# A change to a kernel

A Trainium2 kernel in Tile for eight cores. Each change is traced through the code before it is run; then its result is given, and at the end why.

## The inputs

From the reference program:

~~~python
D_MODEL = 1024
BATCH = 1
SEQ = 512
DEPTH = 1
D_MIX = D_MODEL
ATT_WIDTH = D_MIX // 2
HGRN_WIDTH = D_MIX - ATT_WIDTH
ATT_HEADS = 4
ATT_VDIM = ATT_WIDTH // ATT_HEADS
ATT_QKDIM = ATT_VDIM // 2
HGRN_HEADS = 4
HGRN_VDIM = HGRN_WIDTH // HGRN_HEADS
HGRN_EXPAND = 128
HGRN_FDIM = HGRN_HEADS * HGRN_EXPAND
N_GROUPS = 4
EXPERTS_PER_GROUP = 8
TOP_K = 2
D_EXPERT = 512
ROPE_THETA = 10000.0
NORM_EPS = 1e-6
SUBLN_EPS = 1e-5
Q_BLOCK = 128
CHUNK = 64
IN_COLS = 3 * ATT_WIDTH + 3 * HGRN_FDIM + 2 * HGRN_WIDTH
kernel_name = 'hymba_diffattn_hgrn2_hmoe_encoder'
_drawn_inputs = setup_float32
def setup_float32(seed: int = 0) -> dict:
    key = jax.random.key(0)
    ks = jax.random.split(key, 20)
    f32 = jnp.float32
    nrm = lambda k, shp, s: jax.random.normal(k, shp, f32) * s
    L, D, G, E, F = DEPTH, D_MODEL, N_GROUPS, EXPERTS_PER_GROUP, D_EXPERT
    return {
        'x': nrm(ks[0], (BATCH, SEQ, D), 1.0),
        'w_in': nrm(ks[1], (L, D, IN_COLS), D ** -0.5),
        'w_out': nrm(ks[2], (L, D_MIX, D), D_MIX ** -0.5),
        'g_mix': 1.0 + nrm(ks[3], (L, D), 0.02),
        'lam_params': nrm(ks[4], (L, 4, ATT_QKDIM), 0.1),
        'subln_g': 1.0 + nrm(ks[5], (L, ATT_VDIM), 0.02),
        'hgrn_gnorm_g': 1.0 + nrm(ks[6], (L, HGRN_VDIM), 0.02),
        'hgrn_lb': nrm(ks[7], (2, L + 1, HGRN_FDIM), 0.1),
        'g_ffn': 1.0 + nrm(ks[8], (L, D), 0.02),
        'w_gr': nrm(ks[9], (L, D, G), D ** -0.5),
        'b_gr': nrm(ks[10], (L, G), 0.01),
        'w_er': nrm(ks[11], (L, G, D, E), D ** -0.5),
        'b_er': nrm(ks[12], (L, G, E), 0.01),
        'w_gate': nrm(ks[13], (L, G, E, D, F), D ** -0.5),
        'w_up': nrm(ks[14], (L, G, E, D, F), D ** -0.5),
        'w_down': nrm(ks[15], (L, G, E, F, D), F ** -0.5),
        'g_final': 1.0 + nrm(ks[16], (D,), 0.02),
    }
def setup_float32(seed=0):
    import zlib
    import numpy as np
    out = dict(_drawn_inputs(seed))
    spreads = {}
    factors = {'lam_params': 91.472,
     'subln_g': 8.564,
     'hgrn_gnorm_g': 12.247,
     'hgrn_lb': 6.718,
     'b_gr': 24.059,
     'b_er': 19.931,
     'g_final': 23.401,
     'g_ffn': 5.352}
    for name, (base, spread) in spreads.items():
        noise = np.random.default_rng([zlib.crc32(name.encode()), seed]).standard_normal(out[name].shape)
        drawn = base * np.exp(spread * noise) if base else spread * noise
        out[name] = __import__('jax').numpy.asarray(drawn.astype(out[name].dtype))
    for name, factor in factors.items():
        out[name] = (out[name] * factor).astype(out[name].dtype)
    return out
def setup_inputs():
    return {k: jnp.asarray(v).astype(jnp.bfloat16) for k, v in setup_float32(0).items()}
~~~

## The kernel

This version passes the check below. Parts that the changes do not touch are left out, as marked.

~~~python
import numpy as np
import ml_dtypes
import concourse.bass as bass
from concourse import mybir
F32 = mybir.dt.float32
BF = mybir.dt.bfloat16
I32 = mybir.dt.int32
OP = mybir.AluOpType
AF = mybir.ActivationFunctionType
AX = mybir.AxisListType
ALL = [list(range(8))]
LAMBDA_INIT = 0.8 - 0.6
# ... lines 13 to 19 left out
def host_tables():
    T, half = 512, 32
    eye = np.eye(128, dtype=np.float32)
    flip = eye[::-1].copy()
    ji = np.stack([eye, flip])
    perm = np.zeros((128, 128), np.float32)
# ... lines 26 to 31 left out
    rows = np.arange(128) % 32
    cos = np.cos(ang).T[rows].astype(np.float32)
    sin = np.sin(ang).T[rows].astype(np.float32)
    cs = np.stack([cos, sin], axis=1)
# ... lines 36 to 56 stand in the diff
    out = outs[0]
    tabs = host_tables()
    D = {k: nc.inline_tensor(np.ascontiguousarray(v), name="tab_" + k) for k, v in tabs.items()}
# ... lines 60 to 62 left out
    pid = nc.partition_id()
    head = pid // 2
    dr = pid % 2
    with (
        tc.tile_pool(name="wts", bufs=1) as wp,
        tc.tile_pool(name="keep", bufs=1) as kp,
        tc.tile_pool(name="ps", bufs=8, space=bass.MemoryType.PSUM) as pp,
    ):
# ... lines 71 to 77 stand in the diff
            return pp.tile([128, n], dt, tag="b", name="bank")
        ji16 = kp.tile([128, 128], BF, name="ji16")
        ji32 = kp.tile([128, 130], F32, name="ji32")
        gmix = kp.tile([128, 8], BF, name="gmix")
        gmixf = kp.tile([128, 8], F32, name="gmixf")
        load = nc.sync.dma_start
        load(out=gmix[:], in_=ins["g_mix"][0].rearrange("(k p) -> p k", p=128))
# ... lines 85 to 91 left out
        load(out=win[:, :, HF:HF + 128], in_=wv[:, :, bass.ds(dr * 512 + head * 128 + 2048, 128)])
        load(out=win[:, :, HQ:HQ + 128], in_=wv[:, :, bass.ds(head * 128 + 1536, 128)])
        load(out=ji32[:], in_=D["ji32"][bass.ds(dr, 1)].rearrange("o p f -> (o p) f"))
        f32c = kp.tile([128, 256], F32, name="f32c")
        load(out=f32c[:], in_=D["f32c"][:, :])
# ... lines 97 to 103 stand in the diff
        load(out=lbt[:], in_=lbv[bass.ds(head * 128, 128), bass.ds(dr, 1), :].rearrange("c o l -> c (o l)"))
        load(out=win[:, :, VH:VH + 128], in_=wv[:, :, bass.ds(head * 128 + 1024, 128)])
# ... lines 106 to 115 stand in the diff
            load(out=xo2[64 * h:64 * h + 32, :], in_=xov[h, bass.ds(pid, 1), 0:2].rearrange("s i j f -> (s i) j f"))
            load(out=xo2[64 * h + 32:64 * h + 64, :], in_=xov[h, bass.ds(7 - pid, 1), 2:4].rearrange("s i j f -> (s i) j f"))
        small = kp.tile([128, 1 + 1 + 8], BF, name="small")
        load(out=small[:, 0:1], in_=ins["subln_g"][0].rearrange("(p o) -> p o", o=1))
        load(out=small[:, 1:2], in_=ins["hgrn_gnorm_g"][0].rearrange("(p o) -> p o", o=1))
        load(out=small[:, 2:10], in_=ins["g_ffn"][0].rearrange("(k p) -> p k", p=128))
        wr = kp.tile([128, 8, 36], BF, name="wr")
        load(out=wr[:, :, 0:4], in_=ins["w_gr"][0].rearrange("(k p) g -> p k g", p=128))
        for g in range(4):
# ... lines 125 to 131 stand in the diff
        br = kp.tile([64, 36], BF, name="br")
        load(out=br[:, 0:4], in_=ins["b_gr"][0:1, :].to_broadcast([64, 4]))
# ... lines 134 to 150 stand in the diff
                load_gu(wu, "w_up", g)
        def after(a, b):
            tc.add_manual_dep(a.ins, b.ins.name, mybir.DependencyInfo(mybir.DependencyClass.NoSync, mybir.DependencyReason.DATA), reason="order")
        class InOrder:
            def __init__(self, eng):
                self.eng, self.last = eng, None
            def __getattr__(self, name):
                def call(*a, **k):
                    r = getattr(self.eng, name)(*a, **k)
                    if self.last is not None:
                        after(r, self.last)
                    self.last = r
                    return r
# ... lines 164 to 169 stand in the diff
        E.pool.memset(eps[:], 1e-6)
        eps6 = eps[:, 0:1]
        hot = kp.tile([128, 512], BF, name="hot")
        E.pool.memset(hot[:], 0.0)
        onef = kp.tile([128, 128], F32, name="onef")
        E.pool.memset(onef[:], 1.0)
        oneb = kp.tile([128, 128], BF, name="oneb")
        E.pool.memset(oneb[:], 1.0)
        def warm(n):
            ps = bank()
            for _ in range(n):
                E.pe.matmul(ps[:], hot[:, 0:128], hot[:], start=True, stop=True)
        snd = kp.tile([128, 8, 128], F32, name="snd")
# ... lines 183 to 189 stand in the diff
            act.activation(dst, src, AF.Ln, bias=eps_ap, scale=scale)
            act.activation(dst, dst, AF.Exp, scale=-0.5)
        def sigmoid(dst, src, act=None):
            act = act or E.act
            act.activation(dst, src, AF.Exp, scale=-1.0)
            act.activation(dst, dst, AF.Ln, bias=1.0)
            act.activation(dst, dst, AF.Exp, scale=-1.0)
        def ft(name, w=512, dt=F32, tag=None):
            if tag:
                return fp.tile([128, w], dt, name=name, tag=tag, bufs=1)
            return fp.tile([128, w], dt, name=name)
# ... lines 201 to 240 left out
        for k in range(8):
            if k == 5:
                E.pe.matmul(rbp[:], onef[:], dg[:], start=True, stop=True)
# ... lines 244 to 250 stand in the diff
        E.dve.tensor_scalar(lbf[:, 0:1], lbf[:, 0:1], 1.0, None, OP.add)
        E.dve.reciprocal(lbf[:, 1:2], lbf[:, 0:1])
        E.dve.tensor_scalar(lbf[:, 2:3], lbf[:, 1:2], -1.0, 1.0, OP.mult, OP.add)
# ... lines 254 to 262 left out
        def proj_vi(i):
            ps = pvi[i] = bank()
            for k in range(8):
                for j, src in enumerate((xh, xl)):
# ... lines 267 to 287 stand in the diff
        E.dve.tensor_scalar(nb[:], b[:, 127:512:128], -1.0, None, OP.mult)
        w01 = [fp.tile([128, 512], F32, name=f"w01{i}", tag="dl", bufs=2) for i in range(2)]
        E.act.activation(w01[0][:, 0:256], b[:, 0:256], AF.Exp, bias=b[:, 255:256], scale=-1.0)
# ... lines 291 to 309 left out
        def xw_k(lv, w):
            xws.append(fp.tile([128, 512], F32, name=f"xw{lv}"))
# ... lines 312 to 343 left out
        delta(3)
        xoT = kp.tile([128, 8, 64], BF, name="xoT")
        pxo = bank(BF)
# ... lines 347 to 354 stand in the diff
            ps = psc[i] = bank()
            E.pe.matmul(ps[:], sa[:, i * 128:(i + 1) * 128], sb[:], start=True, stop=False)
            E.pe.matmul(ps[:], sa[0:64, i * 128:(i + 1) * 128], kl[:], start=False, stop=True)
# ... lines 358 to 363 left out
            E.dve.tensor_scalar(dia[:, i, :], identf, mx[:, 8 + i:9 + i], None, OP.mult)
        E.act.activation(dls[2][:], dls[2][:], AF.Exp)
        evac_vi(1)
# ... lines 367 to 373 stand in the diff
        xw_q(2, dls[2])
        score(0)
        score(1)
# ... lines 377 to 394 left out
        pl = bank()
        E.dve.memset(pl[:], 0.0)
        xw_k(4, dls[4])
# ... lines 398 to 406 stand in the diff
        pa1 = bank()
        for n in range(2):
            E.pe.matmul(pa1[:, n * 128:(n + 1) * 128], xws[1][:, 256 * n:256 * n + 128], xws[1][:, 256 * n + 128:256 * n + 256], start=True, stop=True)
# ... lines 410 to 423 left out
        E.pool.tensor_copy(smf[:], small[:])
        gwf = kp.tile([128, 8, 36], F32, name="gwf")
        gwr = kp.tile([128, 8, 2, 36], BF, name="gwr")
# ... lines 427 to 445 stand in the diff
        E.dve.tensor_tensor(lpf[:], lamp[:, 0::2, :], lamp[:, 1::2, :], OP.mult)
        E.dve.tensor_reduce(lam[:, 0:2], lpf[:], AX.X, OP.add)
# ... lines 448 to 453 left out
        def p_t(j):
            ps = bank()
# ... lines 456 to 468 left out
        with tc.collective(replica_groups=ALL, shared_outs=[w2a[:]], sems=1) as cc:
            (rs,) = cc.sems
            inc = cc.remote_dma_broadcast_einops(w2a[:], w2s[:], remote_sem=rs, repeat="R p f -> S p R f")
            cc.wait_inc(rs, inc, acquire=[w2a[:]])
# ... lines 473 to 498 left out
        ps = bank()
# ... lines 500 to 506 left out
        with tc.collective(replica_groups=ALL, shared_outs=[rcv[:]], sems=1) as cc:
            (rs,) = cc.sems
            inc = cc.remote_dma_broadcast_einops(rcv[:], snd[:], remote_sem=rs, rearrange="R p S f -> S p R f")
            cc.wait_inc(rs, inc, acquire=[rcv[:]])
        lx = kp.tile([64, 36], F32, name="lx")
        ps = bank()
# ... lines 513 to 516 left out
        ps = bank()
# ... lines 518 to 521 left out
        zg = kp.tile([128, 4, 64], F32, name="zg")
        gate = kp.tile([128, 4, 64], F32, name="gate")
# ... lines 524 to 526 left out
        late = tc.tile_pool(name="late", bufs=1, reuse_waits="tile")
        lp = late.__enter__()
        wd = lp.tile([128, 4, 4, 1024], BF, name="wd")
        hn_all = lp.tile([128, 4, 1024], BF, name="hn_all")
        cb_all = lp.tile([128, 4, 32], F32, name="cb_all")
        def load_wd(g, src):
            nc.gpsimd.tensor_copy(wd[0:1, g, 0, 0:2], src)
            load(out=wd[:, g], in_=ins["w_down"][0, g, 0].rearrange("(k p) f -> p k f", p=128))
        tok = tc.tile_pool(name="tok", bufs=1)
# ... lines 536 to 616 stand in the diff
                s1, s2 = cc.sems
                i1 = sum(cc.remote_dma_broadcast_einops(hn_all[:, :, 512 * h:512 * h + 512], hnt[64 * h:64 * h + 64, :], remote_sem=s1, repeat=HNP, sizes=dict(i=4)) for h in range(2))
                i2 = cc.remote_dma_broadcast_einops(cb_all[:], cbf, remote_sem=s2, repeat="R (i j) f -> S (R j) i f", sizes=dict(i=4))
                cc.wait_inc(s1, i1, acquire=[hn_all[:]])
                cc.wait_inc(s2, i2, acquire=[cb_all[:]])
            for g in range(4):
# ... lines 623 to 729 stand in the diff
                    row = 128 * i + 16 * (7 - r)
                    (nc.scalar if r % 2 else nc.sync).dma_start(out=out[0, row:row + 16, :], in_=oa[16 * r:16 * r + 16, i])
        late.__exit__(None, None, None)
~~~

## The check

Each version is built for the chip and then run in the instruction-level simulator with its race detector on. The run must end, and the outputs must be finite and agree with the reference within bounds. A version can fail by a data race, a semaphore race, a deadlock, NaN or inf, wrong values, a read of memory that it has not written, or a refusal by the build. The simulator fills memory that was never written with NaN and refuses most reads of bytes that still belong to an earlier tile. Tile gives a tile its slot at its first write; tiles of one tag take their slots in the order in which the code first writes them, while other ready work may be reordered; a deadlock over slots is found when the kernel is built.

## Change 1, to the kernel above

~~~diff
--- before.py
+++ after.py
@@ -36,21 +36,36 @@
     cs = np.stack([cs, cs[:, :, ::-1]])
     s = np.arange(128)[:, None]
     t = np.arange(128)[None, :]
-    m16 = ((s // 16 == t // 16) & (s <= t)).astype(np.int32)
+    m16 = ((s // 16 == t // 16) & (s <= t)).astype(np.uint8)
     m16 = np.tile(m16, (1, 4))
     tri = (s < t).astype(np.float32)
-    iota1 = np.tile(np.arange(1, 129, dtype=np.float32), (128, 1))
-    sel = np.zeros((128, 4, 64), np.float32)
-    for i in range(4):
+    slot = 1024 * (np.arange(256) // 64) + np.arange(256) % 64 + 1.0
+    slot2 = np.arange(128) % 64 + 1.0
+    x7 = np.concatenate([np.arange(7), 64.0 * (np.arange(7) + 1)])
+    slots = np.tile(np.concatenate([slot, slot2, x7]).astype(np.float32), (128, 1))
+    sel = np.zeros((128, 2, 32), np.float32)
+    for i in range(2):
         for p in range(128):
             sel[p, i, 16 * i + p % 16] = 1.0
+    cone = np.ones((128, 128), np.float32)
+    cid = np.zeros((128, 4), np.float32)
+    cid[0] = 1024.0 * np.arange(4)
+    cid[1] = 1.0
+    permh = np.zeros((128, 128), np.float32)
+    for th in range(2):
+        for h in range(2):
+            for t in range(32):
+                permh[64 * h + 32 * th + t, 64 * th + 32 * h + t] = 1.0
+    pair = np.tile(np.eye(64, dtype=np.float32), (2, 2))
+    pair32 = np.zeros((128, 64), np.float32)
+    pair32[:64] = np.tile(np.eye(32, dtype=np.float32), (2, 2))
     fl = np.zeros((2, 128, 2), np.float32)
     fl[0, :, 0] = 1.0
     fl[1, :, 1] = 1.0
-    bfc = np.concatenate([tri, iota1, eye, sel.reshape(128, 256)], axis=1).astype(ml_dtypes.bfloat16)
+    bfc = np.concatenate([tri, cone, eye, sel.reshape(128, 64), cid], axis=1).astype(ml_dtypes.bfloat16)
     return dict(
         ji16=ji.astype(ml_dtypes.bfloat16), ji32=np.concatenate([ji, fl], axis=2), cs=np.ascontiguousarray(cs),
-        pair=np.tile(np.eye(64, dtype=np.float32), (2, 2)), f32c=np.concatenate([eye, perm], axis=1), m16=m16, bfc=bfc,
+        pair=np.concatenate([pair, permh, pair32, slots], axis=1), f32c=np.concatenate([eye, perm], axis=1), m16=m16, bfc=bfc,
     )
 def kernel(tc, ins, outs):
     nc = tc.nc
@@ -71,7 +86,7 @@
         fp = tc.tile_pool(name="front", bufs=1)
         fpc = fp
         fp = fp.__enter__()
-        xt = fp.tile([128, 4, 1024], BF, name="xt")
+        xt = fp.tile([128, 4, 1024], BF, name="xt", tag="xt", bufs=1)
         win = fp.tile([128, 8, 640], BF, name="win")
         def bank(dt=F32):
             n = 512 if dt == F32 else 1024
@@ -97,7 +112,7 @@
         identf, perm = f32c[:, 0:128], f32c[:, 128:256]
         load(out=win[:, :, QK:QK + 64], in_=wv[:, :, bass.ds(head * 128 + dr * 64, 64)])
         load(out=win[:, :, QK + 64:QK + 128], in_=wv[:, :, bass.ds(head * 128 + dr * 64 + 512, 64)])
-        pairt = kp.tile([128, 128], F32, name="pairt")
+        pairt = kp.tile([128, 718], F32, name="pairt")
         load(out=pairt[:], in_=D["pair"][:, :])
         lbt = kp.tile([128, 2], BF, name="lbt")
         lbv = ins["hgrn_lb"][:].rearrange("d l c -> c d l")
@@ -106,10 +121,11 @@
         load(out=win[:, :, VH + 128:VH + 256], in_=wv[:, :, bass.ds(head * 128 + 3072, 128)])
         cs = fp.tile([128, 2, 512], F32, name="cs")
         load(out=cs[:], in_=D["cs"][bass.ds(dr, 1)].rearrange("o p a f -> (o p) a f"))
-        bfc = kp.tile([128, 640], BF, name="bfc")
+        bfc = kp.tile([128, 452], BF, name="bfc")
         load(out=bfc[:], in_=D["bfc"][:, :])
-        tri, iota1, identb = bfc[:, 0:128], bfc[:, 128:256], bfc[:, 256:384]
-        sel = bfc[:, 384:640].rearrange("p (i f) -> p i f", i=4)
+        tri, identb = bfc[:, 0:128], bfc[:, 256:384]
+        cone, cid = bfc[0:2, 128:256], bfc[0:2, 448:452]
+        sel = bfc[:, 384:448].rearrange("p (i f) -> p i f", i=2)
         xo2 = kp.tile([128, 512], BF, name="xo2")
         xov = x.rearrange("(i s j) (h f) -> h s i j f", i=4, s=8, h=2)
         for h in range(2):
@@ -125,7 +141,7 @@
             load(out=wr[:, :, 4 + 8 * g:12 + 8 * g], in_=ins["w_er"][0, g].rearrange("(k p) e -> p k e", p=128))
         wrow = fp.tile([128, 1024], BF, name="wrow")
         load(out=wrow[:], in_=w_out[bass.ds(pid * 128, 128), :])
-        m16 = fp.tile([128, 512], I32, name="m16")
+        m16 = fp.tile([128, 512], mybir.dt.uint8, name="m16")
         load(out=m16[:], in_=D["m16"][:, :])
         whg = wp.tile([128, 8, 512], BF, name="whg")
         load(out=whg[:], in_=wv[:, :, 3584:4096])
@@ -134,17 +150,17 @@
         load(out=br[:, 4:36], in_=ins["b_er"][0:1].rearrange("o g e -> o (g e)").to_broadcast([64, 32]))
         lamp = kp.tile([128, 4, 64], BF, name="lamp")
         load(out=lamp[:], in_=ins["lam_params"][0:1].to_broadcast([128, 4, 64]))
-        gfin = kp.tile([128, 512], BF, name="gfin")
+        gfin = kp.tile([64, 512], BF, name="gfin")
         gffb = kp.tile([128, 512], BF, name="gffb")
         for h in range(2):
             load(out=gffb[64 * h:64 * h + 64, :], in_=ins["g_ffn"][0:1, 512 * h:512 * h + 512].to_broadcast([64, 512]))
-            load(out=gfin[64 * h:64 * h + 64, :], in_=ins["g_final"][512 * h:512 * h + 512].unsqueeze(0).to_broadcast([64, 512]))
+            load(out=gfin[32 * h:32 * h + 32, :], in_=ins["g_final"][512 * h:512 * h + 512].unsqueeze(0).to_broadcast([32, 512]))
         wo = wp.tile([128, 8, 1024], BF, name="wo")
         load(out=wo[:], in_=w_out.rearrange("(k p) c -> p k c", p=128))
-        wg = [wp.tile([128, 8, 512], BF, name=f"wg{g}") for g in range(3)]
-        wu = [wp.tile([128, 8, 512], BF, name=f"wu{g}") for g in range(2)]
+        wg = wp.tile([128, 4, 8, 512], BF, name="wg")
+        wu = wp.tile([128, 4, 8, 512], BF, name="wu")
         def load_gu(w, name, g):
-            load(out=w[g][:], in_=ins[name][0, g, 0].rearrange("(k p) f -> p k f", p=128))
+            load(out=w[:, g], in_=ins[name][0, g, 0].rearrange("(k p) f -> p k f", p=128))
         for g in range(3):
             load_gu(wg, "w_gate", g)
             if g < 2:
@@ -164,6 +180,9 @@
                 return call
         class E:
             pe, act, dve, pool = (InOrder(e) for e in (nc.tensor, nc.scalar, nc.vector, nc.gpsimd))
+            def fresh():
+                for e in (E.pe, E.act, E.dve, E.pool):
+                    e.last = None
         LNEXP = "natural_log_exp_and_others"
         nc.scalar.preload_act_table_set(LNEXP)
         eps = kp.tile([128, 1], F32, name="eps")
@@ -183,7 +202,8 @@
         rcv = kp.tile([128, 8, 128], F32, name="rcv")
         h2 = kp.tile([128, 512], F32, name="h2")
         smf = kp.tile([128, 10], F32, name="smf")
-        pair = pairt[:]
+        pair, permh, pair32 = pairt[:, 0:128], pairt[:, 128:256], pairt[0:64, 256:320]
+        slot, slot2, x7 = pairt[:, 320:576], pairt[:, 576:704], pairt[:, 704:718]
         w2a = kp.tile([128, 8, 36], F32, name="w2a")
         def rsqrt(dst, src, scale, eps_ap, act=None):
             act = act or E.act
@@ -244,7 +264,7 @@
             mm_in(pf, HF, k, 1)
         for k in range(8):
             mm_in(pq, HQ, k, 1)
-        rb = ft("rb")
+        rb = ft("rb", tag="rb")
         lbf = fp.tile([128, 4], F32, name="lbf")
         E.dve.tensor_tensor(lbf[:, 0:1], lbt[:, 1:2], lbt[:, 0:1], OP.subtract)
         E.act.activation(lbf[:, 0:1], lbf[:, 0:1], AF.Exp)
@@ -267,21 +287,21 @@
                     E.pe.matmul(ps[:, 0:256], src[:, k, i * 128:(i + 1) * 128], win[:, k, VH:VH + 256], start=(k == 0 and j == 0), stop=(k == 7 and j == 1))
         def evac_vi(i):
             E.act.activation(vi[:, i, :], pvi[i][:, 0:256], AF.Identity, scale=rcol[:, i:i + 1])
-        z = ft("z")
+        z = ft("z", tag="z")
         E.dve.tensor_tensor(z[:], pf[:], rb[:], OP.mult)
         sigmoid(z[:], z[:])
         sg = z
-        ff = ft("ff")
+        ff = ft("ff", tag="ff")
         E.dve.tensor_scalar(ff[:], sg[:], oml, lb, OP.mult, OP.add)
         kk = ft("kk")
         E.pool.tensor_scalar(kk[:], sg[:], noml, oml, OP.mult, OP.add)
         gl = ff
         E.act.activation(gl[:], ff[:], AF.Ln)
-        zq = ft("zq")
+        zq = ft("zq", tag="zq")
         E.dve.tensor_tensor(zq[:], pq[:], rb[:], OP.mult)
         b = ft("b", tag="u0")
         E.dve.tensor_tensor_scan(b[:], gl[:], gl[:], 0.0, OP.add, OP.bypass)
-        sq = ft("sq")
+        sq = ft("sq", tag="sq")
         sigmoid(sq[:], zq[:])
         qq = ft("qq")
         nb = fp.tile([128, 4], F32, name="nb")
@@ -347,8 +367,8 @@
         for k in range(4):
             E.pe.transpose(pxo[:, k * 128:(k + 1) * 128], xo2[:, k * 128:(k + 1) * 128], identb)
         proj_vi(2)
-        pex = fp.tile([128, 4, 512], F32, name="pex")
-        dia = fp.tile([128, 4, 128], F32, name="dia")
+        pex = fp.tile([128, 4, 512], F32, name="pex", tag="xt", bufs=1)
+        dia = fp.tile([128, 4, 128], F32, name="dia", tag="ff", bufs=1)
         mx = fp.tile([128, 12], F32, name="mx")
         psc = {}
         def score(i):
@@ -367,7 +387,7 @@
         E.act.activation(dls[3][:], dls[3][:], AF.Exp)
         E.dve.tensor_scalar(dd[:], dd[:], -80.0, 80.0, OP.max, OP.min)
         dq = dd
-        dk = ft("dk")
+        dk = ft("dk", tag="sq")
         E.act.activation(dk[:], dd[:], AF.Exp, scale=-1.0)
         E.act.activation(dq[:], dd[:], AF.Exp)
         xw_k(2, dls[2])
@@ -398,9 +418,9 @@
         xw_q(4, dls[4])
         diag(2)
         diag(3)
-        a0 = fp.tile([128, 2, 256], F32, name="a0")
+        a0 = fp.tile([128, 2, 256], F32, name="a0", tag="z", bufs=1)
         a1 = fp.tile([128, 2, 128], F32, name="a1")
-        ad = fp.tile([128, 4, 128], F32, name="ad")
+        ad = fp.tile([128, 4, 128], F32, name="ad", tag="zq", bufs=1)
         pa0 = bank()
         for s in range(2):
             E.pe.matmul(pa0[:, s * 256:(s + 1) * 256], xws[0][:, s * 128:(s + 1) * 128], xws[0][:, 256:512], start=True, stop=True)
@@ -427,19 +447,19 @@
         E.pool.tensor_tensor(gwf[:], wr[:], smf[:, 2:10].unsqueeze(2).to_broadcast([128, 8, 36]), OP.mult)
         E.pool.tensor_copy(gwr[:, :, 0], gwf[:])
         E.pool.tensor_tensor(gwr[:, :, 1], gwf[:], gwr[:, :, 0], OP.subtract)
-        wrt = fp.tile([128, 8, 128], BF, name="wrt")
+        wrt = fp.tile([128, 8, 128], BF, name="wrt", tag="rb", bufs=1)
         pwr = bank(BF)
         for k in range(8):
             E.pe.transpose(pwr[:, k * 128:(k + 1) * 128], wrow[:, k * 128:(k + 1) * 128], identb)
         E.act.copy(wrt[:].rearrange("p k t -> p (k t)"), pwr[:])
         xoh = kp.tile([128, 2, 8, 64], BF, name="xoh")
-        xog = ft("xog", tag="u2")
+        xog = ft("xog", tag="sc")
         xogv = xog[:].rearrange("p (k t) -> p k t", k=8)
         E.pool.tensor_tensor(xogv, xoT[:], gmixf[:].unsqueeze(2).to_broadcast([128, 8, 64]), OP.mult)
         E.pool.tensor_copy(xoh[:, 0], xogv)
         E.pool.tensor_tensor(xoh[:, 1], xogv, xoh[:, 0], OP.subtract)
         so = kp.tile([128, 2], F32, name="so")
-        jo = ft("jo", 512, BF)
+        jo = ft("jo", 512, BF, tag="u1")
         E.act.activation(jo[:], xo2[:], AF.Square, accum_out=so[:, 0:1])
         lpf = kp.tile([128, 2, 64], F32, name="lpf")
         lam = kp.tile([128, 4], F32, name="lam")
@@ -536,81 +556,82 @@
         tp_ = tok.__enter__()
         rv = rcv[:].rearrange("p (h c) (k t) -> p h c k t", c=2, k=2)
         ob = tp_.tile([128, 2, 4, 64], F32, name="ob")
-        nc.vector.scalar_tensor_tensor(ob[:, 0], rv[:, :, 1, 0, ::-1], lam[:, 2:3], rv[:, :, 0, 0, :], OP.mult, OP.add)
+        E.dve.scalar_tensor_tensor(ob[:, 0], rv[:, :, 1, 0, ::-1], lam[:, 2:3], rv[:, :, 0, 0, :], OP.mult, OP.add)
         nc.gpsimd.tensor_tensor(ob[:, 1], rv[:, :, 0, 1, :], rv[:, :, 1, 1, ::-1], OP.add)
         for w, g in ((wu, 2), (wg, 3), (wu, 3)):
-            w.append(lp.tile([128, 8, 512], BF, name=f"{'wg' if w is wg else 'wu'}{g}"))
-            nc.gpsimd.tensor_copy(w[g][0:1, 0, 0:2], rcv[0:1, 0, 0:2])
+            nc.gpsimd.tensor_copy(w[0:1, g, 0, 0:2], rcv[0:1, 0, 0:2])
             load_gu(w, "w_gate" if w is wg else "w_up", g)
         if True:
             osq = tp_.tile([128, 2, 256], F32, name="osq")
             cat = tp_.tile([128, 8, 64], F32, name="cat")
             cath = tp_.tile([128, 8, 64], BF, name="cath")
             obf = ob[:].rearrange("p a h t -> p a (h t)")
-            nc.scalar.activation(osq[:, 0, :], obf[:, 0], AF.Square, scale=0.1 ** 0.5)
-            nc.scalar.activation(osq[:, 1, :], obf[:, 1], AF.Square)
-            nc.vector.tensor_tensor(gate[:], zg[:], gate[:], OP.mult)
+            E.act.activation(osq[:, 0, :], obf[:, 0], AF.Square, scale=0.1 ** 0.5)
+            E.act.activation(osq[:, 1, :], obf[:, 1], AF.Square)
+            E.dve.tensor_tensor(gate[:], zg[:], gate[:], OP.mult)
             nc.gpsimd.tensor_tensor(ob[:, 1], ob[:, 1], gate[:], OP.mult)
             warm(8)
             ps = bank()
-            nc.tensor.matmul(ps[:], onef[:], osq[:].rearrange("p a f -> p (a f)"), start=True, stop=True)
+            E.pe.matmul(ps[:], onef[:], osq[:].rearrange("p a f -> p (a f)"), start=True, stop=True)
             ron = tp_.tile([128, 2, 256], F32, name="ron")
             rsqrt(ron[:].rearrange("p a f -> p (a f)"), ps[:], 1.0 / 128, eps6)
             for a, gcol in ((0, gsub[:]), (1, smf[:, 1:2])):
-                nc.vector.scalar_tensor_tensor(cat[:, 4 * a:4 * a + 4].rearrange("p h t -> p (h t)"), obf[:, a], gcol, ron[:, a, :], OP.mult, OP.mult)
-                nc.scalar.copy(cath[:, 4 * a:4 * a + 4], cat[:, 4 * a:4 * a + 4])
+                E.dve.scalar_tensor_tensor(cat[:, 4 * a:4 * a + 4].rearrange("p h t -> p (h t)"), obf[:, a], gcol, ron[:, a, :], OP.mult, OP.mult)
+                E.act.copy(cath[:, 4 * a:4 * a + 4], cat[:, 4 * a:4 * a + 4])
             warm(6)
             ph = bank()
+            E.pe.matmul(ph[:], identb, xo2[:], start=True, stop=False, skip_group_check=True)
             for c in range(8):
                 for hf_ in range(2):
-                    nc.tensor.matmul(ph[64 * hf_:64 * hf_ + 64, :], cath[:, c, :], wo[:, c, hf_ * 512:(hf_ + 1) * 512], start=(c == 0), stop=(c == 7), skip_group_check=True)
+                    E.pe.matmul(ph[64 * hf_:64 * hf_ + 64, :], cath[:, c, :], wo[:, c, hf_ * 512:(hf_ + 1) * 512], start=False, stop=(c == 7), skip_group_check=True)
             pl2 = bank()
             for c in range(8):
-                nc.tensor.matmul(pl2[0:64, 0:36], cat[:, c, :], w2a[:, c, :], start=(c == 0), stop=(c == 7))
+                E.pe.matmul(pl2[0:64, 0:36], cat[:, c, :], w2a[:, c, :], start=(c == 0), stop=(c == 7))
             lraw = tp_.tile([64, 36], F32, name="lraw")
-            nc.vector.tensor_tensor(lraw[:], pl2[0:64, 0:36], lx[:], OP.add)
-            nc.vector.tensor_tensor(h2[:], ph[:], xo2[:], OP.add)
+            E.dve.tensor_tensor(lraw[:], pl2[0:64, 0:36], lx[:], OP.add)
+            E.dve.tensor_copy(h2[:], ph[:])
             st = tp_.tile([128, 2], F32, name="st")
             jh = tp_.tile([128, 512], BF, name="jh")
-            nc.scalar.activation(jh[:], h2[:], AF.Square, accum_out=st[:, 0:1])
+            E.act.activation(jh[:], ph[:], AF.Square, accum_out=st[:, 0:1])
             pc = bank()
-            nc.tensor.matmul(pc[:, 0:1], pair, st[:, 0:1], start=True, stop=True)
+            E.pe.matmul(pc[:, 0:1], pair, st[:, 0:1], start=True, stop=True)
             rhc = st[:, 1:2]
             rsqrt(rhc, pc[:, 0:1], 1.0 / 1024, eps6)
             lg = tp_.tile([64, 36], F32, name="lg")
-            nc.vector.scalar_tensor_tensor(lg[:], lraw[:], st[0:64, 1:2], br[:], OP.mult, OP.add)
+            E.dve.scalar_tensor_tensor(lg[:], lraw[:], st[0:64, 1:2], br[:], OP.mult, OP.add)
             hnt = tp_.tile([128, 512], BF, name="hnt")
-            nc.vector.scalar_tensor_tensor(hnt[:], h2[:], rhc, gffb[:], OP.mult, OP.mult)
+            E.dve.scalar_tensor_tensor(hnt[:], h2[:], rhc, gffb[:], OP.mult, OP.mult)
             warm(20)
+            E.fresh()
             rt = tp_.tile([64, 16], F32, name="rt")
             gm, ngm, gs, pg = rt[:, 0:1], rt[:, 1:2], rt[:, 2:3], rt[:, 3:4]
-            nc.vector.tensor_reduce(gm, lg[:, 0:4], AX.X, OP.max)
-            nc.vector.tensor_scalar(ngm, gm, -1.0, None, OP.mult)
+            E.dve.tensor_reduce(gm, lg[:, 0:4], AX.X, OP.max)
+            E.dve.tensor_scalar(ngm, gm, -1.0, None, OP.mult)
             ge = tp_.tile([64, 4], F32, name="ge")
-            nc.scalar.activation(ge[:], lg[:, 0:4], AF.Exp, bias=ngm, accum_out=gs)
-            nc.vector.reciprocal(pg, gs)
+            E.act.activation(ge[:], lg[:, 0:4], AF.Exp, bias=ngm, accum_out=gs)
+            E.dve.reciprocal(pg, gs)
             goh = tp_.tile([64, 4], F32, name="goh")
-            nc.vector.tensor_scalar(goh[:], lg[:, 0:4], gm, None, OP.is_equal)
+            E.dve.tensor_scalar(goh[:], lg[:, 0:4], gm, None, OP.is_equal)
             es4 = tp_.tile([64, 4, 8], F32, name="es4")
-            nc.vector.tensor_tensor(es4[:], lg[:, 4:36].rearrange("p (g e) -> p g e", g=4), goh[:].unsqueeze(2).to_broadcast([64, 4, 8]), OP.mult)
+            E.dve.tensor_tensor(es4[:], lg[:, 4:36].rearrange("p (g e) -> p g e", g=4), goh[:].unsqueeze(2).to_broadcast([64, 4, 8]), OP.mult)
             es = tp_.tile([64, 8], F32, name="es")
-            nc.vector.tensor_reduce(es[:], es4[:].rearrange("p g e -> p e g"), AX.X, OP.add)
+            E.dve.tensor_reduce(es[:], es4[:].rearrange("p g e -> p e g"), AX.X, OP.add)
             t8 = tp_.tile([64, 8], F32, name="t8")
-            nc.vector.max(t8[:], es[:])
+            E.dve.max(t8[:], es[:])
             dv2, w2, w1 = rt[:, 4:5], rt[:, 5:6], rt[:, 6:7]
-            nc.vector.tensor_tensor(dv2, t8[:, 1:2], t8[:, 0:1], OP.subtract)
-            nc.scalar.activation(w2, dv2, AF.Exp)
-            nc.vector.tensor_scalar(w1, w2, 1.0, None, OP.add)
-            nc.vector.reciprocal(w1, w1)
-            nc.vector.tensor_tensor(w1, w1, pg, OP.mult)
-            nc.vector.tensor_tensor(w2, w2, w1, OP.mult)
+            E.dve.tensor_tensor(dv2, t8[:, 1:2], t8[:, 0:1], OP.subtract)
+            E.act.activation(w2, dv2, AF.Exp)
+            E.dve.tensor_scalar(w1, w2, 1.0, None, OP.add)
+            E.dve.reciprocal(w1, w1)
+            E.dve.tensor_tensor(w1, w1, pg, OP.mult)
+            E.dve.tensor_tensor(w2, w2, w1, OP.mult)
             o1 = tp_.tile([64, 8], F32, name="o1")
             o2 = tp_.tile([64, 8], F32, name="o2")
-            nc.vector.tensor_scalar(o1[:], es[:], t8[:, 0:1], w1, OP.is_equal, OP.mult)
-            nc.vector.tensor_scalar(o2[:], es[:], t8[:, 1:2], w2, OP.is_equal, OP.mult)
-            nc.vector.tensor_tensor(o1[:], o1[:], o2[:], OP.add)
+            E.dve.tensor_scalar(o1[:], es[:], t8[:, 0:1], w1, OP.is_equal, OP.mult)
+            E.dve.tensor_scalar(o2[:], es[:], t8[:, 1:2], w2, OP.is_equal, OP.mult)
+            E.dve.tensor_tensor(o1[:], o1[:], o2[:], OP.add)
             cb = tp_.tile([64, 4, 8], F32, name="cb")
-            nc.vector.tensor_tensor(cb[:], o1[:].unsqueeze(1).to_broadcast([64, 4, 8]), goh[:].unsqueeze(2).to_broadcast([64, 4, 8]), OP.mult)
+            E.dve.tensor_tensor(cb[:], o1[:].unsqueeze(1).to_broadcast([64, 4, 8]), goh[:].unsqueeze(2).to_broadcast([64, 4, 8]), OP.mult)
             cbf = cb[:].rearrange("p g e -> p (g e)")
             HNP = "R (i j) f -> S (R j) i f"
             with tc.collective(replica_groups=ALL, shared_outs=[hn_all[:], cb_all[:]], sems=2) as cc:
@@ -623,107 +644,216 @@
                 load_wd(g, hn_all[0:1, 0, 0:2])
         tok.__exit__(None, None, None)
         with tc.tile_pool(name="moe", bufs=1) as mp, tc.tile_pool(name="moe2", bufs=2) as mp2:
-            we = mp.tile([128, 4, 4], F32, name="we")
+            nm = E.dve
             cbv = cb_all[:].rearrange("p i (g e) -> p i g e", g=4)
-            nc.vector.tensor_copy(we[:], cbv[:, :, :, bass.ds(pid, 1)].rearrange("p i g o -> p i (g o)"))
-            web = mp.tile([128, 4, 4], BF, name="web")
-            nc.vector.tensor_copy(web[:], we[:])
+            mine = cbv[:, :, :, bass.ds(pid, 1)].rearrange("p i g o -> p i (g o)")
             msk = mp.tile([128, 4, 4], BF, name="msk")
-            nc.vector.tensor_scalar(msk[:], we[:], 0.0, None, OP.is_gt)
+            nm.tensor_scalar(msk[:], mine, 0.0, None, OP.is_gt)
             pps = bank()
             for i in range(4):
+                o = pps[:, 4 * i:4 * i + 4]
+                E.pe.matmul(o, cone, cid, start=True, stop=False)
                 for s in range(i + 1):
-                    nc.tensor.matmul(pps[:, 4 * i:4 * i + 4], oneb[:] if s < i else tri, msk[:, s, :], start=(s == 0), stop=(s == i))
-            pos = mp.tile([128, 4, 4], F32, name="pos")
-            nc.vector.scalar_tensor_tensor(pos[:], pps[:, 0:16].rearrange("p (i g) -> p i g", i=4), 1.0, msk[:], OP.add, OP.mult)
-            P = mp.tile([128, 4, 4, 128], BF, name="P")
+                    E.pe.matmul(o, oneb[:] if s < i else tri, msk[:, s, :], start=False, stop=(s == i))
             for i in range(4):
-                for g in range(4):
-                    nc.vector.tensor_scalar(P[:, i, g, :], iota1, pos[:, i, g:g + 1], None, OP.is_equal)
-            xg = mp.tile([128, 8, 4, 128], BF, name="xg", tag="s8a")
+                E.pe.matmul(pps[:, 16:20], oneb[:], msk[:, i, :], start=(i == 0), stop=(i == 3))
+            k4 = mp.tile([128, 4, 4], F32, name="k4")
+            key = mp.tile([128, 4], F32, name="key")
+            nm.tensor_tensor(k4[:], pps[:, 0:16].rearrange("p (i g) -> p i g", i=4), msk[:], OP.mult)
+            nm.tensor_reduce(key[:], k4[:], AX.X, OP.add)
+            P = mp.tile([128, 4, 256], BF, name="P")
+            for i in range(4):
+                nm.tensor_scalar(P[:, i, :], slot, key[:, i:i + 1], None, OP.is_equal)
+            x28 = mp.tile([128, 4, 7], F32, name="x28")
+            ext = mp.tile([128, 4], F32, name="ext")
+            cum = mp.tile([128, 4], F32, name="cum")
+            l28 = mp.tile([128, 7, 4], F32, name="l28")
+            eb = mp.tile([128, 7], F32, name="eb")
+            sx = mp.tile([128, 7], F32, name="sx")
+            ids = mp.tile([128, 7], F32, name="ids")
+            ei = mp.tile([128, 8], I32, name="ei")
+            b7, t7 = x7[:, 0:7], x7[:, 7:14]
+            nm.tensor_tensor(x28[:], pps[:, 16:20].unsqueeze(2).to_broadcast([128, 4, 7]), t7.unsqueeze(1).to_broadcast([128, 4, 7]), OP.is_gt)
+            nm.tensor_reduce(ext[:], x28[:], AX.X, OP.add)
+            nm.tensor_tensor_scan(cum[:], ext[:], ext[:], 0.0, OP.add, OP.bypass)
+            nm.tensor_tensor(l28[:], b7.unsqueeze(2).to_broadcast([128, 7, 4]), cum[:].unsqueeze(1).to_broadcast([128, 7, 4]), OP.is_ge)
+            nm.tensor_reduce(eb[:], l28[:], AX.X, OP.add)
+            nm.tensor_tensor(l28[:], l28[:], ext[:].unsqueeze(1).to_broadcast([128, 7, 4]), OP.mult)
+            nm.tensor_reduce(sx[:], l28[:], AX.X, OP.add)
+            nm.scalar_tensor_tensor(ids[:], sx[:], -64.0, t7, OP.mult, OP.add)
+            nm.scalar_tensor_tensor(ids[:], eb[:], 1024.0, ids[:], OP.mult, OP.add)
+            nm.tensor_scalar(ei[:, 0:7], eb[:], 3.0, None, OP.min)
+            nm.tensor_copy(ei[:, 7:8], cum[:, 3:4])
+            ke = mp.tile([128, 4], F32, name="ke")
+            PE_ = mp.tile([128, 4, 128], BF, name="PE_")
+            nm.tensor_scalar(ke[:], key[:], ids[:, 0:1], None, OP.subtract)
+            for i in range(4):
+                nm.tensor_scalar(PE_[:, i, :], slot2, ke[:, i:i + 1], None, OP.is_equal)
+            web = mp.tile([128, 4], BF, name="web")
+            wsum = mp.tile([128, 4], F32, name="wsum")
+            nm.tensor_reduce(wsum[:], mine, AX.X, OP.add)
+            nm.tensor_copy(web[:], wsum[:])
+            xg = mp.tile([128, 8, 320], BF, name="xg")
             for k in range(8):
                 ps = bank()
                 for i in range(4):
-                    nc.tensor.matmul(ps[:], hn_all[:, i, k * 128:(k + 1) * 128], P[:, i].rearrange("p g s -> p (g s)"), start=(i == 0), stop=(i == 3))
-                dst = xg[:, k].rearrange("p g s -> p (g s)")
+                    E.pe.matmul(ps[:, 0:256], hn_all[:, i, k * 128:(k + 1) * 128], P[:, i], start=(i == 0), stop=(i == 3))
                 if k % 2:
-                    nc.scalar.copy(dst, ps[:])
+                    E.act.copy(xg[:, k, 0:256], ps[:, 0:256])
                 else:
-                    nc.vector.tensor_copy(dst, ps[:])
-            PT = mp.tile([128, 4, 512], BF, name="PT")
-            wsp = bank()
-            for g in range(4):
-                for i in range(4):
-                    nc.tensor.matmul(wsp[:, g:g + 1], P[:, i, g, :], web[:, i, g:g + 1], start=(i == 0), stop=(i == 3))
-            wsl = mp.tile([128, 4], F32, name="wsl")
-            nc.vector.tensor_copy(wsl[:], wsp[:, 0:4])
-            ys = mp.tile([128, 4, 1024], BF, name="ys")
-            hids = []
-            def gate_up(g):
-                pg_, pu = bank(), bank()
-                for w, p in ((wg, pg_), (wu, pu)):
+                    E.dve.tensor_copy(xg[:, k, 0:256], ps[:, 0:256])
+            hid = mp.tile([128, 5, 4, 64], BF, name="hid")
+            silu_last = []
+            def gate_up(j, w_g, w_u):
+                pg = bank()
+                for u, w in enumerate((w_g, w_u)):
                     for f in range(4):
                         for k in range(8):
-                            nc.tensor.matmul(p[:, f * 128:(f + 1) * 128], w[g][:, k, f * 128:(f + 1) * 128], xg[:, k, g, :], start=(k == 0), stop=(k == 7))
-                sl = mp2.tile([128, 512], F32, name="sl")
-                si = nc.scalar.activation(sl[:], pg_[:], AF.Silu)
-                hid = mp2.tile([128, 512], BF, name="hid")
-                nc.vector.tensor_tensor(hid[:], sl[:], pu[:], OP.mult)
-                hids.append(hid)
-                return si
-            def down(g):
-                pt = bank(BF)
+                            E.pe.matmul(pg[:, u * 256 + f * 64:u * 256 + f * 64 + 64], w(k, f), xg[:, k, 64 * j:64 * j + 64], start=(k == 0), stop=(k == 7))
+                sl = mp2.tile([128, 256], F32, name="sl")
+                silu_last.append(E.act.activation(sl[:], pg[:, 0:256], AF.Silu))
+                E.dve.tensor_tensor(hid[:, j].rearrange("p f s -> p (f s)"), sl[:], pg[:, 256:512], OP.mult)
+            def static(w, g):
+                return lambda k, f: w[:, g, k, f * 128:(f + 1) * 128]
+            gate_up(0, static(wg, 0), static(wu, 0))
+            pwx = bank(BF)
+            for i in range(4):
+                E.pe.transpose(pwx[:, i * 128:(i + 1) * 128], PE_[:, i], identb)
+            PT = mp.tile([128, 3, 512], BF, name="PT")
+            E.dve.tensor_copy(PT[:, 2, :], pwx[:, 0:512])
+            pse = bank()
+            for k in range(8):
                 for i in range(4):
-                    nc.tensor.transpose(pt[:, i * 128:(i + 1) * 128], P[:, i, g, :], identb)
-                nc.vector.tensor_copy(PT[:, g, :], pt[:, 0:512])
+                    E.pe.matmul(pse[:, k * 64:(k + 1) * 64], hn_all[:, i, k * 128:(k + 1) * 128], PE_[:, i, 0:64], start=(i == 0), stop=(i == 3))
+            E.act.copy(xg[:, :, 256:320], pse[:].rearrange("p (k s) -> p k s", k=8))
+            gate_up(1, static(wg, 1), static(wu, 1))
+            wsp = bank()
+            for q in range(3):
+                for i in range(4):
+                    E.pe.matmul(wsp[:, q:q + 1], PE_[:, i] if q == 2 else P[:, i, 128 * q:128 * q + 128], web[:, i:i + 1], start=(i == 0), stop=(i == 3))
+            wsl = mp.tile([128, 3], F32, name="wsl")
+            E.dve.tensor_copy(wsl[:], wsp[:, 0:3])
+            pwt = bank(BF)
+            for q in range(2):
+                for i in range(4):
+                    E.pe.transpose(pwt[:, q * 512 + i * 128:q * 512 + (i + 1) * 128], P[:, i, 128 * q:128 * q + 128], identb)
+            E.dve.tensor_copy(PT[:, 0:2].rearrange("p q t -> p (q t)"), pwt[:])
+            ys = mp.tile([128, 2, 1024], BF, name="ys")
+            yse = mp.tile([128, 512], BF, name="yse")
+            def down(q):
                 for hf_ in range(2):
                     py = bank()
                     for f in range(4):
-                        nc.tensor.matmul(py[:], hids[g][:, f * 128:(f + 1) * 128], wd[:, g, f, hf_ * 512:(hf_ + 1) * 512], start=(f == 0), stop=(f == 3))
+                        for e in range(2):
+                            E.pe.matmul(py[64 * e:64 * e + 64, :], hid[:, 2 * q + e, f], wd[:, 2 * q + e, f, hf_ * 512:(hf_ + 1) * 512], start=(f == 0), stop=(f == 3), skip_group_check=True)
                     if hf_:
-                        nc.scalar.activation(ys[:, g, 512:1024], py[:], AF.Identity, scale=wsl[:, g:g + 1])
+                        E.act.activation(ys[:, q, 512:1024], py[:], AF.Identity, scale=wsl[:, q:q + 1])
                     else:
-                        nc.vector.tensor_scalar(ys[:, g, 0:512], py[:], wsl[:, g:g + 1], None, OP.mult)
-            gate_up(0)
-            for g in range(1, 4):
-                si = gate_up(g)
-                down(g - 1)
-            after(nc.scalar.preload_act_table_set(LNEXP), si)
-            down(3)
-            yp = mp.tile([128, 4, 1024], BF, name="yp", tag="s8b")
+                        E.dve.tensor_scalar(ys[:, q, 0:512], py[:], wsl[:, q:q + 1], None, OP.mult)
+            gate_up(2, static(wg, 2), static(wu, 2))
+            down(0)
+            gate_up(3, static(wg, 3), static(wu, 3))
+            e0 = nc.tensor.value_load(ei[0:1, 0:1], min_val=0, max_val=3)
+            def dyn(w, e):
+                return lambda k, f: w[:, bass.ds(e, 1), k, f * 128:(f + 1) * 128].rearrange("p o f -> p (o f)")
+            gate_up(4, dyn(wg, e0), dyn(wu, e0))
+            after(nc.scalar.preload_act_table_set(LNEXP), silu_last[-1])
+            down(1)
+            pye = [bank(), bank()]
+            for hf_ in range(2):
+                for f in range(4):
+                    E.pe.matmul(pye[hf_][0:64, :], hid[:, 4, f], wd[:, bass.ds(e0, 1), f, hf_ * 512:(hf_ + 1) * 512].rearrange("p o f -> p (o f)"), start=(f == 0), stop=(f == 3))
+            E.dve.tensor_scalar(yse[0:64, :], pye[0][0:64, :], wsl[0:64, 2:3], None, OP.mult)
+            E.act.activation(yse[64:128, :], pye[1][0:64, :], AF.Identity, scale=wsl[0:64, 2:3])
+            yp = mp.tile([128, 4, 1024], BF, name="yp")
+            yr = mp.tile([128, 4, 1024], BF, name="yr")
             for i in range(4):
+                pss = [bank(), bank()]
+                for q in range(2):
+                    for hf_ in range(2):
+                        E.pe.matmul(pss[hf_][:], PT[:, q, i * 128:(i + 1) * 128], ys[:, q, hf_ * 512:(hf_ + 1) * 512], start=(q == 0), stop=False)
                 for hf_ in range(2):
-                    ps = bank()
-                    for g in range(4):
-                        nc.tensor.matmul(ps[:], PT[:, g, i * 128:(i + 1) * 128], ys[:, g, hf_ * 512:(hf_ + 1) * 512], start=(g == 0), stop=(g == 3))
-                    if hf_:
-                        nc.scalar.copy(yp[:, i, 512:1024], ps[:])
-                    else:
-                        nc.vector.tensor_copy(yp[:, i, 0:512], ps[:])
-            yr = mp.tile([128, 4, 1024], BF, name="yr", tag="s8a")
-            with tc.collective(replica_groups=ALL, shared_outs=[yr[:]], sems=1) as cc:
-                (s1,) = cc.sems
-                i1 = cc.remote_dma_broadcast_einops(yr[:], yp[:], remote_sem=s1, rearrange="R (S a) i f -> S (R a) i f")
-                cc.wait_inc(s1, i1, acquire=[yr[:]])
-            yf = mp.tile([128, 512], F32, name="yf")
-            sqs = mp.tile([128, 2], F32, name="sqs")
-            jk = mp.tile([128, 512], BF, name="jk")
-            ps = bank()
-            for i in range(4):
-                for hf_ in range(2):
-                    nc.tensor.matmul(ps[64 * hf_:64 * hf_ + 64, :], sel[:, i, :], yr[:, i, hf_ * 512:(hf_ + 1) * 512], start=(i == 0), stop=(i == 3), skip_group_check=True)
-            nc.vector.tensor_tensor(yf[:], ps[:], h2[:], OP.add)
-            nc.scalar.activation(jk[:], yf[:], AF.Square, accum_out=sqs[:, 0:1])
-            pc = bank()
-            nc.tensor.matmul(pc[:, 0:1], pair, sqs[:, 0:1], start=True, stop=True)
-            rsqrt(sqs[:, 1:2], pc[:, 0:1], 1.0 / 1024, eps6)
-            of = mp.tile([128, 512], BF, name="of")
-            nc.vector.scalar_tensor_tensor(of[:], yf[:], sqs[:, 1:2], gfin[:], OP.mult, OP.mult)
-            oa = mp.tile([128, 4, 1024], BF, name="oa", tag="s8b")
-            with tc.collective(replica_groups=ALL, shared_outs=[oa[:]], sems=1) as cc:
-                (s1,) = cc.sems
-                i1 = sum(cc.remote_dma_broadcast_einops(oa[:, :, 512 * h:512 * h + 512], of[64 * h:64 * h + 64, :], remote_sem=s1, repeat=HNP, sizes=dict(i=4)) for h in range(2))
-                cc.wait_inc(s1, i1, acquire=[oa[:]])
+                    rows = slice(64 * hf_, 64 * hf_ + 64)
+                    E.pe.matmul(pss[hf_][:], PT[rows, 2, i * 128:(i + 1) * 128], yse[rows, :], start=False, stop=True)
+                E.dve.tensor_copy(yp[:, i, 0:512], pss[0][:])
+                E.act.copy(yp[:, i, 512:1024], pss[1][:])
+            nblk = nc.values_load(ei[0:1, 7:8], min_val=0, max_val=7)
+            with tc.If(nblk > 1):
+                with tc.For_i(1, nblk) as bi, tc.tile_pool(name="more", bufs=1) as fb:
+                    eb_ = nc.tensor.value_load(ei[0:1, bass.ds(bi, 1)], min_val=0, max_val=3)
+                    kf = fb.tile([128, 4], F32, name="kf")
+                    Pf = fb.tile([128, 4, 128], BF, name="Pf")
+                    nc.vector.tensor_tensor(kf[:], key[:], ids[:, bass.ds(bi, 1)].to_broadcast([128, 4]), OP.subtract)
+                    for i in range(4):
+                        nc.vector.tensor_scalar(Pf[:, i, :], slot2, kf[:, i:i + 1], None, OP.is_equal)
+                    pf_ = bank()
+                    for k in range(8):
+                        for i in range(4):
+                            nc.tensor.matmul(pf_[:, k * 64:(k + 1) * 64], hn_all[:, i, k * 128:(k + 1) * 128], Pf[:, i, 0:64], start=(i == 0), stop=(i == 3))
+                    xf = fb.tile([128, 8, 64], BF, name="xf")
+                    nc.vector.tensor_copy(xf[:].rearrange("p k s -> p (k s)"), pf_[:])
+                    pg = bank()
+                    for u, w in enumerate((dyn(wg, eb_), dyn(wu, eb_))):
+                        for f in range(4):
+                            for k in range(8):
+                                nc.tensor.matmul(pg[:, u * 256 + f * 64:u * 256 + f * 64 + 64], w(k, f), xf[:, k, :], start=(k == 0), stop=(k == 7))
+                    sf = fb.tile([128, 256], F32, name="sf")
+                    sigmoid(sf[:], pg[:, 0:256], nc.scalar)
+                    nc.vector.tensor_tensor(sf[:], sf[:], pg[:, 0:256], OP.mult)
+                    hf = fb.tile([128, 4, 64], BF, name="hf")
+                    nc.vector.tensor_tensor(hf[:].rearrange("p f s -> p (f s)"), sf[:], pg[:, 256:512], OP.mult)
+                    pt_ = bank(BF)
+                    for i in range(4):
+                        nc.tensor.transpose(pt_[:, i * 128:(i + 1) * 128], Pf[:, i], identb)
+                    Tf = fb.tile([128, 512], BF, name="Tf")
+                    nc.vector.tensor_copy(Tf[:], pt_[:, 0:512])
+                    pw = bank()
+                    for i in range(4):
+                        nc.tensor.matmul(pw[:, 0:1], Pf[:, i], web[:, i:i + 1], start=(i == 0), stop=(i == 3))
+                    wf = fb.tile([128, 1], F32, name="wf")
+                    nc.vector.tensor_copy(wf[:], pw[:, 0:1])
+                    yf_ = fb.tile([64, 1024], BF, name="yf_")
+                    for hh in range(2):
+                        py = bank()
+                        for f in range(4):
+                            nc.tensor.matmul(py[0:64, :], hf[:, f], wd[:, bass.ds(eb_, 1), f, hh * 512:(hh + 1) * 512].rearrange("p o f -> p (o f)"), start=(f == 0), stop=(f == 3))
+                        nc.vector.tensor_scalar(yf_[:, hh * 512:(hh + 1) * 512], py[0:64, :], wf[0:64], None, OP.mult)
+                    for i in range(4):
+                        for hh in range(2):
+                            ps = bank()
+                            nc.tensor.matmul(ps[:], Tf[0:64, i * 128:(i + 1) * 128], yf_[:, hh * 512:(hh + 1) * 512], start=True, stop=True)
+                            yv = yp[:, i, hh * 512:(hh + 1) * 512]
+                            nc.vector.tensor_tensor(yv, ps[:], yv, OP.add)
+            E.fresh()
+            pfin = []
+            for th in range(2):
+                ps = bank()
+                pfin.append(ps)
+                E.pe.matmul(ps[0:64, :], permh[:, 64 * th:64 * th + 64], h2[:], start=True, stop=False, skip_group_check=True)
+            with tc.collective(replica_groups=ALL, shared_outs=[yr[:]], sems=2) as cc:
+                for th in range(2):
+                    v = slice(2 * th, 2 * th + 2)
+                    inc = cc.remote_dma_broadcast_einops(yr[:, v], yp[:, v], remote_sem=cc.sems[th], rearrange="R (S a) i f -> S (R a) i f")
+                    cc.wait_inc(cc.sems[th], inc, acquire=[yr[:, v]])
+            oa = mp.tile([128, 4, 1024], BF, name="oa")
+            sqs = mp.tile([64, 4], F32, name="sqs")
+            jk = mp.tile([64, 512], BF, name="jk")
+            of = mp.tile([64, 2, 512], BF, name="of")
+            for th in range(2):
+                ps = pfin[th]
+                for i in range(2):
+                    for h in range(2):
+                        E.pe.matmul(ps[32 * h:32 * h + 32, :], sel[:, i, :], yr[:, 2 * th + i, h * 512:(h + 1) * 512], start=False, stop=(i == 1), skip_group_check=True)
+                c = sqs[:, 2 * th:2 * th + 2]
+                E.act.activation(jk[:], ps[0:64, :], AF.Square, accum_out=c[:, 0:1])
+                pc = bank()
+                E.pe.matmul(pc[0:64, 0:1], pair32, c[:, 0:1], start=True, stop=True)
+                rsqrt(c[:, 1:2], pc[0:64, 0:1], 1.0 / 1024, eps[0:64, 0:1])
+                E.dve.scalar_tensor_tensor(of[:, th], ps[0:64, :], c[:, 1:2], gfin[:], OP.mult, OP.mult)
+            with tc.collective(replica_groups=ALL, shared_outs=[oa[:]], sems=2) as cc:
+                for th in range(2):
+                    inc = sum(cc.remote_dma_broadcast_einops(oa[:, 2 * th:2 * th + 2, 512 * h:512 * h + 512], of[32 * h:32 * h + 32, th], remote_sem=cc.sems[th], repeat=HNP, sizes=dict(i=2)) for h in range(2))
+                    cc.wait_inc(cc.sems[th], inc, acquire=[oa[:, 2 * th:2 * th + 2]])
             nc.sync.dma_start(out=out[0, 0:256].rearrange("(i p) f -> p i f", p=128), in_=oa[:, 0:2])
             for i in range(2, 4):
                 for r in range(8):
~~~

### Trace

1. Diff in order.
   - Host tables: m16 becomes uint8; iota1 gives way to cone and cid; sel shrinks to [128,2,32]; permh, pair32, slot, slot2 and x7 join pair.
   - Front tags: pex takes "xt", dia "ff", dk "sq", a0 "z", ad "zq", wrt "rb", xog "sc", jo "u1".
   - Weights: wg and wu become single [128,4,8,512] tiles in wp. gfin goes to 64 rows.
   - Tok section: calls go through E, xo2 enters ph by an identity matmul, and E.fresh is added.
   - MoE: 64-slot blocks per group, one dynamic extra block, an If/For_i for the rest, then two-half collectives.

2. Table widths. bfc: 128+128+128+64+4 = 452, and slices end at 384, 448 and 452. pair: 128+128+64+256+128+14 = 718, and slices end at 128, 256, 320, 576, 704 and 718. Both agree with the tiles. cid's largest entry, 3072, is exact in bf16.

3. Front tags by bytes. xt is 4·1024·2 = 8192 and pex 4·512·4 = 8192. dia, a0, ad and wrt are each 2048, equal to a 512-wide F32 tile. jo is 1024. Does an old tile have a reader after the new first write? z is read by ff and kk, and ff by Ln and the scan, all printed before dia and a0. The readers of sq, zq and xt, and the other tiles of tags "sc" and "u1", are partly left out. The printed order shows no late reader. m16's user is also left out, so its legality as uint8 cannot be confirmed.

4. Space. wp grows by 3·8192 = 24576. The front gives back 8192 (pex), six times 2048 (dia, dk, a0, ad, wrt, xog), about 1024 (jo) and 1536 (m16), near 23 KB; pairt adds 2360. Growth while the front lives is a few KiB, and the total cannot be formed from the printed lines. The late pool loses its 24576.

5. Late weight loads. `nc.gpsimd.tensor_copy(w[0:1, g, 0, 0:2], rcv[0:1, 0, 0:2])` writes only group g's bytes, then the load overwrites them, ordered by Tile. wu gets 0,1 early and 2,3 late; wg gets 0–2 early and 3 late. A dynamic index thus reads four written groups.

6. ph accumulation. `E.pe.matmul(ph[:], identb, xo2[:], start=True` sets bits on all quadrants and 512 columns. The following half-height matmuls use start=False, so they add. That is the Trainium skill's PSUM rule: a set bit means accumulate. Afterwards DVE copies ph while ScalarE squares it. Could two readers collide in one bank? The same page says read against read raises PSUM_COLLISION; here both reads are of one tile, and Tile serializes two engines on one bank of a tensor. That closes it.

7. pps. Group i=0 issues start=True on columns 0:4, then finishes before i=1 begins. Each start clears bits, not data, so completed columns survive; columns 16:20 come last. The value is 1024g + 1 + prior tokens. After masking and reducing over g, key is one number per token, or 0.

8. Slots. slot[j·64+s] = 1024j + s + 1, so P takes the first 64 tokens per group. x28 counts thresholds 64..448: a count of 64 gives ext 0, 65 gives 1, 512 gives 7. With at most 512 tokens, total extras stay ≤ 7. Suppose ext = [0,2,0,1]: cum = [0,2,2,3].
   - b=0: eb=1, sx=0, ids = 64+1024.
   - b=1: ids = 128+1024.
   - b=2: eb=3, sx=2, ids = 192−128+3072 = 3136.
   - b=3: eb=4, and ids exceeds 4096, so nothing matches; ei clamps to 3.

   No token is lost or counted twice. ei columns 0:7 and 7:8 are all written before value_load.

9. Gate and down. gate_up(j) reads xg 64j..64j+64; j=4 reads 256:320, written by the pse copy before it. pg holds gate in 0:256 and up in 256:512, exactly one bank. down(0) uses hid 0,1 and down(1) hid 2,3, writing partitions 0:64 and 64:128. Does the second half's start wipe the first? They lie in different quadrants, so no. ys row 64e+s matches PT, the transpose of P[:, i, 128q:128q+128].

10. Extra block. PE_ repeats 64 columns twice, so PT[64:128,2] equals PT[0:64,2]. yse[0:64] holds output half 0 and yse[64:128] half 1, both scaled by wsl[0:64,2:3], written before. The final matmul for half 1 contracts rows 64:128 into its own bank pss[1]. Are different row tiles sharing a bank at once? The two 64-row matmuls target pss[0] and pss[1], separate banks; each earlier writer of those banks uses all 128 rows, including the rows whose weights the next one replaces, and the TensorE page has matmuls complete in program order. No row-tile pair shares a bank.

11. Banks and order. At most a few are live: pye is two, pss two, then pfin two plus pc. Every E chain follows code order, and each slot's previous release precedes its next writer in that order, so no cycle appears. The value_load waits on DVE work that needs no later PE work.

12. If/For_i. nblk ≤ 7, and extras start from bi=1 because ids[0] was the static block. The loop adds to yp, written in full earlier. All tiles in it are written before being read; Tf[0:64] pairs with the 64-row yf_. An expected load of 512·2/32 = 32 tokens makes the branch rare, but its arithmetic matches. E.fresh after it drops chain edges across the loop. `tc.For_i(1, nblk)` without a step rests on the builder's default, which is not printed.

13. Tail. permh maps h2 row 64h+32th+t to row 32h+t of pfin[th]. It is issued with start=True, and sel then adds yr[:, 2th+i] into rows 32h with start=False. sel puts i=0 on rows 0–15 and i=1 on 16–31, the xo2 token order. pair32 sums rows t and 32+t, and gfin rows 32h carry half h. All agree.

14. Collectives. For each th every core sends before it waits, on its own semaphore cc.sems[th]. Could a th=1 arrival satisfy the th=0 wait? Separate semaphores prevent it. oa's increments sum over two h sends, and the wait uses that sum. yr and oa no longer share tags, so no earlier contents are at risk. The sent blocks of 32 rows with i=2 fill oa[:, 2th:2th+2], and the unchanged output stores fit that layout.

15. Weighing. No printed line yields a fault. The residual risks are the unprinted space total, the m16 user and the left-out tag readers. The riskiest new access is the dynamic weight read `w[:, bass.ds(e, 1), k, ...]`; the `nm.tensor_scalar(ei[:, 0:7], eb[:], 3.0, None, OP.min)` bound and the four load_gu writes close it. The forecast is a pass.

Verdict before the run: it passes the check (chance of passing: 77 in 100).

### Result

The version was refused by the build.

~~~text
ValueError: Not enough space for pool "moe2" with 2 kb per partition, max_allocated=0 in MemoryType.SB. There was 1.71875 kb per partition left
Pool allocated at kernel.py:725
~~~

## Trying a fix

The message says pool "moe2" needs 2 kb per partition, two `sl` buffers of 256 F32, and 1.71875 kb (1760 bytes) are left. The change dropped the tags "s8a" and "s8b" from the pool "moe", so `yp`, `yr` and `oa` take 8192 bytes each on top of `xg`'s 5120. The shortfall is 288 bytes, but the pool "more" opens later while both pools live: with 32-byte padding its tiles take 32+1024+1024+1024+512+1024+32+2048 = 6720. A repair must therefore supply 288+6720 = 7008 bytes. `oa` is first written after `yp` has been sent, so one slot serves both and frees 8192. Sharing `xg` with `yr` would free only 5120, too little alone.

~~~diff
--- before.py
+++ after.py
@@ -766,5 +766,5 @@
             E.dve.tensor_scalar(yse[0:64, :], pye[0][0:64, :], wsl[0:64, 2:3], None, OP.mult)
             E.act.activation(yse[64:128, :], pye[1][0:64, :], AF.Identity, scale=wsl[0:64, 2:3])
-            yp = mp.tile([128, 4, 1024], BF, name="yp")
+            yp = mp.tile([128, 4, 1024], BF, name="yp", tag="s8b")
             yr = mp.tile([128, 4, 1024], BF, name="yr")
             for i in range(4):
@@ -836,5 +836,5 @@
                     inc = cc.remote_dma_broadcast_einops(yr[:, v], yp[:, v], remote_sem=cc.sems[th], rearrange="R (S a) i f -> S (R a) i f")
                     cc.wait_inc(cc.sems[th], inc, acquire=[yr[:, v]])
-            oa = mp.tile([128, 4, 1024], BF, name="oa")
+            oa = mp.tile([128, 4, 1024], BF, name="oa", tag="s8b")
             sqs = mp.tile([64, 4], F32, name="sqs")
             jk = mp.tile([64, 512], BF, name="jk")
~~~

The room becomes 1760+8192 = 9952 bytes; "moe2" takes 2048 and "more" about 6720, leaving about 1184. The new risk is a peer's write to `oa` before this core's sends of `yp` have read it. The version before the change used this same pair of tiles in one slot and passed, with all sends of `yp` before the collective of `oa`. The dynamic loop and the dynamic weight reads have not yet been run and may hide another fault. Chance of passing: 72 in 100.

The patched version passed the check.

The pass confirms that one slot for `yp` and `oa` gives "moe2" and "more" enough room; the patched version was not run on a chip. The patch cures the fault. It gives up the separate slot of `oa`, so arrivals in `oa` must again wait until this core's sends of `yp` have read their source. The run does not show whether the body under `tc.If(nblk > 1)` executed.

## Why change 1 failed

With bufs=1 and without `offset=`, tiles of one tag share a slot as large as the largest of them, while tiles of different tags each add their own padded bytes for as long as the pool lives. Pools opened inside it come on top. Before the change, `yr` lay in the slot of `xg` and `oa` in that of `yp`, so two slots of 8192 bytes served four tiles.

On a chip. The build refuses this version, so no program exists and nothing reaches a chip.

The trace in hindsight. Step 4 went wrong. It added up only the stage at which the front lives, wrote "the total cannot be formed from the printed lines", and never summed "moe", "moe2" or "more". Step 14 saw that "yr and oa no longer share tags" and took it only as a safety gain, not as extra bytes: beside `xg`'s 5120 bytes and `yp`'s 8192, two further tiles of 8192 replace what two slots of 8192 had held, 13312 more.

The printed tiles suffice. `wp` holds 90112 bytes, the late pool 41472, the printed `kp` tiles about 31456 and "moe" 47328: 210368. "moe2" (2048) and "more" (6720) bring 219136, against roughly 208 KiB (212992) usable by the Trainium skill's SBUF page. Unprinted tiles that live at this stage can only add to this. Up to "moe2" the printed tiles reach 212416 bytes, only a few hundred inside that rough limit; by the 1760 bytes that the message leaves, unprinted tiles take several hundred more, so the refusal already comes at "moe2". The pool "more" would have overrun the space even without them.

Step 15 did list the space total as a residual risk, yet left it uncounted; its "No printed line yields a fault" is false, since the printed tiles alone exceed the space. The run of the patched version shows no second fault.

To carry over. When a change drops shared tags on large tiles or moves tiles between pools, add up every pool alive at the late stage, nested loop pools included, instead of stopping at the stage where the diff also saves space.
